# A change to a kernel

A Trainium2 kernel in raw Bass. Each change is traced through the code before it is run; then its result is given, and at the end why.

## The inputs

From the reference program:

~~~python
D_MODEL = 1024
BATCH = 1
SEQ = 256
DEPTH = 1
PLE_DIM = 256
D_FF = 2816
N_HEADS = 8
N_KV_HEADS = 2
HEAD_DIM = 64
HEADS_PER_GROUP = N_HEADS // N_KV_HEADS
NSA_WIDTH = N_HEADS * HEAD_DIM
KV_WIDTH = N_KV_HEADS * HEAD_DIM
S5_WIDTH = D_MODEL - NSA_WIDTH
S5_GROUP = 16
S5_GROUPS = S5_WIDTH // S5_GROUP
S5_STATE = 64
CMP_LEN = 32
CMP_STRIDE = 16
CMP_HIDDEN = 256
SEL_BLOCK = 64
SEL_TOPK = 16
WINDOW = 512
Q_BLOCK = 128
ROPE_THETA = 10000.0
RMS_EPS = 1e-6
NEG = -1e30
BIG = 1e9
IN_COLS = NSA_WIDTH + 6 * KV_WIDTH + 3 * N_HEADS + S5_WIDTH
DEPTH_2 = 2
CTX_LEN = 256
GRID_W = 64
N_BRANCH = 3
BRANCH_W = D_MODEL // 2
RET_HEADS = 4
RET_DK = BRANCH_W // RET_HEADS
DIFF_HEADS = 4
DIFF_DV = BRANCH_W // DIFF_HEADS
DIFF_DQK = DIFF_DV // 2
MLP_GROUPS = 4
MLP_GW = BRANCH_W // MLP_GROUPS
CHUNK = 128
RET_CHUNK = 128
ROPE_BASE = 10000.0
EPS = 1e-6
KV_SIZES = (BRANCH_W, BRANCH_W, BRANCH_W, BRANCH_W)
REST_SIZES = (BRANCH_W,) * 7 + (N_BRANCH * D_MODEL,)
def setup_inputs(seed=0):
    out = dict(first_inputs(seed))
    for name, value in second_inputs(seed + 1).items():
        if name != "x":
            out[name + "_2"] = value
    return out
def setup_inputs(seed=0):
    import zlib
    import numpy as np
    out = dict(_drawn_inputs(seed))
    spreads = {}
    factors = {'norm_mix': 3.14,
     'cmp_pe_k': 8.0,
     'cmp_pe_v': 2.784,
     's5_a_re': 8.0,
     's5_a_im': 2.718,
     's5_log_dt': 2.754,
     's5_b_re': 3.87,
     's5_b_im': 3.838,
     's5_c_re': 3.842,
     's5_c_im': 3.794,
     's5_b_glu': 8.0,
     'norm_ffn2': 2.827,
     'norm_ple': 6.127,
     'g_post_2': 2.675,
     'diff_lambda_q_2': 4.123,
     'diff_lambda_k_2': 8.0}
    for name, (base, spread) in spreads.items():
        noise = np.random.default_rng([zlib.crc32(name.encode()), seed]).standard_normal(out[name].shape)
        drawn = base * np.exp(spread * noise) if base else spread * noise
        out[name] = jnp.asarray(drawn.astype(out[name].dtype))
    for name, factor in factors.items():
        out[name] = (out[name] * factor).astype(out[name].dtype)
    return out
~~~

## The kernel

This version passes the check below. Parts that the changes do not touch are left out, as marked.

~~~python
from contextlib import ExitStack
import numpy as np
import concourse.bass as bass
from concourse import mybir
ACT = mybir.ActivationFunctionType
ALU = mybir.AluOpType
AX_X = mybir.AxisListType.X
F32 = mybir.dt.float32
F32R = mybir.dt.float32r
I32 = mybir.dt.int32
BF16 = mybir.dt.bfloat16
P = 128
AREA = 25472
D = 1024
KT = D // P
T = 256
TT = T // P
FF = 2816
FT = FF // P
UW = 1024
RING = 4
HI = 3
HEADS, HD = 8, 64
NCMP, CLEN, CSTR = 15, 32, 16
NST = 16
BW = 512
# ... lines 27 to 32 stand in the diff
PI2_HI = 6.28125
PI2_LO = float(np.float32(2.0 * np.pi - 6.28125))
MAGIC = float(np.float32(1.5 * 2 ** 23))
LOG2E = float(np.float32(np.log2(np.e)))
LN2_HI = 0.693359375
LN2_LO = float(np.float32(np.log(2.0) - 0.693359375))
TAYLOR = [1.0 / 5040, 1.0 / 720, 1.0 / 120, 1.0 / 24, 1.0 / 6, 0.5, 1.0]
def stream_plan():
    names = []
    def ffn(tag):
        names.extend([(tag, "w1", 0), (tag, "w3", 0)])
        for f in range(FT - 1):
            names.extend([(tag, "w1", f + 1), (tag, "w3", f + 1), (tag, "w2", f)])
        names.append((tag, "w2", FT - 1))
    ffn("ffn1")
    names.extend([("u", j) for j in range(4)] + [("kc",), ("vc",)])
# ... lines 49 to 55 stand in the diff
    names.extend([("plew", c) for c in range(2)] + [("pleg", j) for j in range(KT)])
    for l in range(LAYERS):
        for part in ("dk", "dq"):
            names.extend([(part, l, j) for j in range(4)])
        names.extend([("dv", l, c) for c in range(4)])
        names.extend([("dg", l, j) for j in range(4)])
        for part in ("rk", "rq"):
# ... lines 63 to 66 left out
        names.extend([(part, l, j) for part in ("mu", "mg") for j in range(4)])
# ... lines 68 to 71 left out
UNITS = stream_plan()
UNIT = {name: i for i, name in enumerate(UNITS)}
NU = len(UNITS)
SPLIT_KINDS = ("ffn1", "ffn2", "u", "kc", "vc", "q", "ks", "kw", "vg", "pleg", "dk", "dq", "dv", "dg",
               "rk", "rq", "rv", "rg", "mv", "mu", "mg", "mlog")
SPLIT_UNITS = [name for name in UNITS if name[0] in SPLIT_KINDS]
SPLIT = {name: n for n, name in enumerate(SPLIT_UNITS)}
FU = 3 * FT
LOW = {}
for _name in SPLIT_UNITS:
    _who = "dve" if _name[0] in ("ffn1", "ffn2") else "pool"
# ... lines 83 to 89 stand in the diff
    ("b_im", 512), ("c_re", 512), ("c_im", 512), ("pe", 32), ("w2k", 128), ("w2v", 128),
    ("cos1", 256), ("sin1", 256), ("causal", 128), ("cmask", 32), ("cneg", 32), ("gmask", 2),
]
PACK2 = [
# ... lines 94 to 96 left out
width = lambda parts: sum(n for _, n in parts)
# ... lines 98 to 101 left out
NPK = width(PACK) + max(width(PACK1), width(PACK2))
# ... lines 103 to 138 left out
def head_steps(l):
# ... lines 140 to 144 left out
    slots[11].append(("rot", "rk"))
    slots[12].append(("rot", "rq"))
    for step in range(len(RET[l]) + 2):
# ... lines 148 to 154 stand in the diff
        def sem(name):
            return es.enter_context(nc.semaphore(name))
        pk = sb("pk", [P, NPK])
        def c(name, a=0, b=None):
            off, n = OFF[name]
            return pk[:, off + a:off + (n if b is None else b)]
        with nc.sbuf_tensor("ring", [P, RING, UW], F32) as ring:
            pass
        w_lo = sb("w_lo", [P, RING, UW], F32R)
        w_hi = sb("w_hi", [P, HI, UW], F32R)
# ... lines 165 to 177 stand in the diff
        with nc.sbuf_tensor("hid_hi", [P, 4, T], F32R) as hid_hi, nc.sbuf_tensor("hid_lo", [P, 4, T], F32R) as hid_lo:
            pass
        hid = [hid_hi, hid_lo]
        area = sb("area", [P, AREA])
# ... lines 182 to 192 left out
        bakA = cut(2, 2 * T)
# ... lines 194 to 199 left out
        uT = cut(4, T)
        bT = cut(2, 4, P)
        cneg_re = cut(512)
        cneg_im = cut(512)
        s5v = cut(24, NST)
# ... lines 205 to 220 left out
        bre, bim = (exprob[:, n, :, :].rearrange("p a b -> p (a b)")[:, 0:512] for n in range(2))
# ... lines 222 to 241 left out
        sp = cut(4, 16)
# ... lines 243 to 246 left out
        vn = diffv
        unnormed = diffz
        ps = es.enter_context(nc.psum_tensor("ps", [P, 8 * 512], F32))
# ... lines 250 to 255 stand in the diff
        unit_loaded = [sem(f"unit_loaded{s}") for s in range(RING)]
        units_multiplied = sem("units_multiplied")
        act_evac = sem("act_evac")
        dve_evac = sem("dve_evac")
        dve_step = sem("dve_step")
        act_step = sem("act_step")
        pool_step = sem("pool_step")
        squares_ready = sem("squares_ready")
        sumsq_ready = sem("sumsq_ready")
        rstd_ready = sem("rstd_ready")
        scaled_ready = sem("scaled_ready")
        normed_ready = sem("normed_ready")
        silu_ready = sem("silu_ready")
        hidden_ready = sem("hidden_ready")
        resid_ready = sem("resid_ready")
        masks_ready = sem("masks_ready")
        cs_ready = sem("cs_ready")
        mods_ready = sem("mods_ready")
        stored = sem("stored")
        S = {}
        def s(name):
            if name not in S:
                S[name] = sem(name)
            return S[name]
        EV = {"act": act_evac, "dve": dve_evac}
        def wait_taken(eng, name):
            _, _, who, count = BANK[name]
            eng.wait_ge(EV[who], count)
# ... lines 284 to 287 left out
        def product(eng, *name):
            eng.wait_ge(units_multiplied, UNIT[name] + 1)
        def w_parts(name):
            return w_hi[:, SPLIT[name] % HI, :], w_lo[:, UNIT[name] % RING, :]
        def low_part(eng, name, body=0):
            who, count = LOW[name]
            raw = ring[:, UNIT[name] % RING, :]
# ... lines 295 to 309 stand in the diff
                    sp.wait_ge(units_multiplied, RING * r + (u + 1 - RING))
                    sp.dma_start(ring[:, u, :], stream[RING * r + u]).then_inc(unit_loaded[u], 16)
            for u in range(rounds * RING, NU):
                sp.wait_ge(units_multiplied, u + 1 - RING)
                sp.dma_start(ring[:, u % RING, :], stream[u]).then_inc(unit_loaded[u % RING], 16)
            sp.wait_ge(resid_ready, RESID_BLOCK2 + LAYERS * KT)
            sp.dma_start(out, h[:, :, :]).then_inc(stored, 16)
            sp.wait_ge(stored, 16)
        @block.tensor
        def _(pe):
            def unit(name, rounds=0):
                u = UNIT[name]
                pe.wait_ge(unit_loaded[u % RING], 16 * (u // RING + 1) + 16 * rounds)
                return ring[:, u % RING, :]
            def split_unit(name, body=0):
                who, count = LOW[name]
                pe.wait_ge(lo_ready[who], count + body)
# ... lines 327 to 335 left out
            def sumsq(n, tokens):
                for k in range(KT):
                    pe.wait_ge(squares_ready, KT * n + k + 1)
                    src = (sq if n < 5 else sq2)[:, k, 0:tokens]
                    m = pe.matmul(bank(7, 0, tokens), c("ones"), src, start=(k == 0), stop=(k == KT - 1))
                m.then_inc(sumsq_ready, 1)
            def ffn(tag, n_norm, n_ffn):
                sumsq(n_norm, T)
                def up(f, body=0):
                    for half, w in enumerate(("w1", "w3")):
                        wt = split_unit((tag, w, f), body)
                        for k in range(KT):
                            if f == 0 and half == 0:
                                pe.wait_ge(normed_ready, NORMED[n_norm] + k + 1)
                            m = exact(bank(4 + f % 4, T * half, T), wt, (all_p, slice(P * k, P * k + P)),
                                      hn, (all_p, k, slice(0, T)), k == 0 and half == 0, k == KT - 1)
                        m.then_inc(units_multiplied, 1)
                def down(f, body=0, hidden=0):
                    wt = split_unit((tag, "w2", f), body)
                    pe.wait_ge(hidden_ready, FT * n_ffn + f + 1 + hidden)
                    for j in range(KT):
                        m = exact(bank(j // 2, T * (j % 2), T), wt, (all_p, slice(P * j, P * j + P)),
                                  hid, (all_p, f % 4, all_t), f == 0 and j % 2 == 0, f == FT - 1)
                    m.then_inc(units_multiplied, 1)
                up(0)
                up(1)
                down(0)
                with pe.Fori(0, (FT - 2) // 4) as it:
                    for f in range(1, 5):
                        up(f + 1, 12 * it)
                        down(f, 12 * it, 4 * it)
# ... lines 367 to 372 stand in the diff
                    m = pe.transpose(bank(4 + part, P * j, P), src[:, P * j:P * j + P], c("ident"))
            m.then_inc(s("s5_bt"), 1)
            sumsq(1, T)
            def project(name, first=False, tokens=T, cols=None, n_norm=0, kt=KT, src=None):
                split = name in SPLIT
                wt = split_unit(name) if split else unit(name)
# ... lines 379 to 389 left out
                m.then_inc(units_multiplied, 1)
# ... lines 391 to 401 left out
            for cc_ in range(3):
                wt = split_unit(("vg", cc_))
# ... lines 404 to 409 left out
                m.then_inc(units_multiplied, 1)
# ... lines 411 to 415 left out
            for kv, tag in enumerate(("cmpk", "cmpv")):
                for cc_ in range(4):
                    wt = unit((tag, cc_))
# ... lines 419 to 425 left out
                    m.then_inc(units_multiplied, 1)
# ... lines 427 to 437 left out
            pe.wait_ge(s("roped"), 3)
# ... lines 439 to 448 left out
            def s5_in(i):
                if i == 0:
                    pe.wait_ge(s("s5_b_copied"), 1)
                    wait_taken(pe, ("u", 3))
                    pe.wait_ge(s("roped"), 3)
# ... lines 454 to 494 left out
            def weigh(i):
# ... lines 496 to 499 left out
                col = 5 * 512 + T * (j % 2)
                rows = slice(HD * g, HD * g + HD)
                if i % 4 == 0:
                    pe.matmul(ps[:, col:col + T], vbd[32 * j:32 * j + 32, :], pct[32 * j:32 * j + 32, :],
                              start=True, stop=False, skip_group_check=True)
                vv = P * br + HD * g
                pe.matmul(ps[rows, col:col + T], vtok[:, 0, vv:vv + HD], pt[:, i % 2, 0:2 * P],
# ... lines 507 to 527 stand in the diff
                    s5_out(i - 1)
                if i >= 2:
                    weigh(i - 2)
            for cc_ in range(2):
                wt = unit(("glu", cc_))
                for j in (2 * cc_, 2 * cc_ + 1):
                    bank_free(pe, ("glu", j))
                    if j == 0:
                        pe.wait_ge(s("pt_ready"), NST)
# ... lines 537 to 540 left out
                m.then_inc(units_multiplied, 1)
# ... lines 542 to 547 left out
            for cc_ in range(2):
                wt = unit(("plew", cc_))
# ... lines 550 to 558 left out
                m.then_inc(units_multiplied, 1)
# ... lines 560 to 563 left out
            def project2(name, l, tokens, first=False, src=None):
                split = name in SPLIT
                wt = split_unit(name) if split else unit(name)
# ... lines 567 to 575 left out
                m.then_inc(units_multiplied, 1)
            def project_values(part, l, cc_, tiles):
                wt = split_unit((part, l, cc_))
# ... lines 579 to 585 left out
                m.then_inc(units_multiplied, 1)
# ... lines 587 to 686 left out
            for l in range(LAYERS):
# ... lines 688 to 713 left out
                for g in range(4):
                    n = 4 * l + g
                    if g == 0:
                        wait_taken(pe, ("mv", l, tok // P - 1))
# ... lines 718 to 726 left out
                for f in range(KT):
                    for b in range(3):
                        project2(("mlog", l, b, f), l, tok)
                    for b, o in enumerate((o_ret, o_mlp, o_dif)):
                        if b != 1:
                            wt = unit(("wbo", l, f, b // 2))
# ... lines 733 to 738 left out
                        if b != 0:
                            m.then_inc(units_multiplied, 1)
# ... lines 741 to 746 left out
        def _(act):
            steps = [0]
            def link(ins):
                steps[0] += 1
                ins.then_inc(act_step, 1)
                act.wait_ge(act_step, steps[0])
# ... lines 753 to 756 left out
            def root(n, src, tokens, sumsq_sem, count, width, done, col=0):
                act.wait_ge(sumsq_sem, count)
                link(act.activation(lnr[:, col:col + tokens], src, ACT.Ln, bias=eps[:, 0:1], scale=1.0 / width))
                act.activation(rstd[:, col:col + tokens], lnr[:, col:col + tokens], ACT.Exp, scale=-0.5).then_inc(done, 1)
            done = [0]
            def high_part(name, body=0):
                n, u = SPLIT[name], UNIT[name]
                act.wait_ge(unit_loaded[u % RING], 16 * (u // RING + 1) + 16 // RING * body)
                if n >= HI:
                    act.wait_ge(units_multiplied, UNIT[SPLIT_UNITS[n - HI]] + 1 + body)
# ... lines 767 to 771 left out
            def prepare(name):
                upto = sum(1 for v in SPLIT_UNITS if UNIT[v] <= UNIT[name]) + 2
                while done[0] < min(upto, len(SPLIT_UNITS)) and UNIT[SPLIT_UNITS[done[0]]] <= UNIT[name] + 3:
                    high_parts(1)
            def ffn(tag, n):
                def gate(f, count):
# ... lines 778 to 795 stand in the diff
                act.activation(dst, bank(BANK[name][0], 0, tokens), func, **kw).then_inc(act_evac, 1)
            def hn_high(n):
                for k in range(KT):
                    act.wait_ge(s("norm_full"), KT * n + k + 1)
                    act.activation(hn[0][:, k, 0:T], sq[:, k, 0:T], ACT.Copy).then_inc(s("hn_high"), 1)
            act.wait_ge(consts_loaded, 16 * NC_DMAS)
            act.wait_ge(s("eps_set"), 1)
            squares(0, h, consts_loaded, [16 * NC_DMAS] * KT)
            high_parts(1)
# ... lines 805 to 811 stand in the diff
            squares(1, h, resid_ready, [k // 2 + 1 for k in range(KT)])
            high_parts(1)
            root(1, bank(7, 0, T), T, sumsq_ready, 2, D, rstd_ready)
            hn_high(1)
            high_parts(1)
            for i in range(NST):
# ... lines 818 to 827 stand in the diff
                take(("q", j), zq[:, j, :])
            take(("ks",), zq[:, 4, :])
            take(("kw",), zq[:, 5, :])
            prepare(("vg", 2))
# ... lines 832 to 838 left out
            act.wait_ge(s("roped"), 1)
# ... lines 840 to 864 left out
            for i in range(NST + 2):
                if i < NST:
                    act.wait_ge(s("maxes"), i + 1)
                    act.activation(ex[:, i % 2, 0:P], bank(i % 2, 0, P), ACT.Exp, scale=HD ** -0.5,
                                   bias=stat[:, i % 2, 2:3], accum_out=stat[:, i % 2, 4:5]).then_inc(s("exps"), 1)
                    act.activation(ex[:, i % 2, P:3 * P], bank(i % 2, P, 2 * P), ACT.Exp, scale=HD ** -0.5,
                                   bias=stat[:, i % 2, 3:4], accum_out=stat[:, i % 2, 5:6]).then_inc(s("exps"), 1)
# ... lines 872 to 892 left out
            act.dma_start(pk[:, width(PACK):width(PACK + PACK2)], pack2).then_inc(block2_loaded, 16)
            act.dma_start(hc[:, :, :], ctx_in).then_inc(block2_loaded, 16)
# ... lines 895 to 911 left out
            act.activation(sp[:, 1, :], sp[:, 0, :], ACT.Ln, bias=1.0).then_inc(s("lay_act"), 1)
            act.wait_ge(s("lay_dve"), 1)
            act.activation(sp[:, 3, 0:4], sp[:, 2, 0:4], ACT.Exp).then_inc(s("lay_act"), 1)
# ... lines 915 to 1052 left out
        def _(dve):
            steps = [0]
            def link(ins):
                steps[0] += 1
                ins.then_inc(dve_step, 1)
                dve.wait_ge(dve_step, steps[0])
            tt_, ts, stt = dve.tensor_tensor, dve.tensor_scalar, dve.scalar_tensor_tensor
            def norm(n, gain):
                dve.wait_ge(rstd_ready, n + 1)
                for k in range(KT + 2):
                    if k < KT:
                        stt(sq[:, k, 0:T], h[:, k, :], c(gain, k, k + 1), rstd[:, 0:T], ALU.mult, ALU.mult)\
                            .then_inc(s("norm_full"), 1)
                    if k >= 2:
# ... lines 1067 to 1072 stand in the diff
                    stt(h[:, k, :], h[:, k, :], c("g_final", k, k + 1), rstd[:, 0:T], ALU.mult, ALU.mult).then_inc(resid_ready, 1)
            def ffn(tag, n):
                def gated(f, count):
                    v, hi, lo = sil[:, f % 4, :], hid[0][:, f % 4, :], hid[1][:, f % 4, :]
                    dve.wait_ge(silu_ready, count)
                    tt_(v, v, bank(4 + f % 4, T, T), ALU.mult).then_inc(s("gated"), 1)
                    dve.wait_ge(s("gated"), count)
                    dve.tensor_copy(hi, v).then_inc(s("hid_high"), 1)
# ... lines 1081 to 1163 stand in the diff
                w = b - a
                z = zq[:, a:b, :]
                tmp = t1024[:, 0:T * w].rearrange("p (a b) -> p a b", b=T)
                rot = ps[:, 4 * 512 + T * a:4 * 512 + T * b].rearrange("p (a b) -> p a b", b=T)
                tab = lambda name: c(name).unsqueeze(1).broadcast_to([P, w, T])
                if n > 0:
                    dve.wait_ge(s("roped"), n)
                tt_(tmp, rot, tab("sin1"), ALU.mult)
                link(tt_(z, z, tab("cos1"), ALU.mult))
                tt_(z, z, tmp, ALU.add).then_inc(s("roped"), 1)
# ... lines 1174 to 1183 left out
            for g in range(2):
                ts(vbd[:, HD * g:HD * g + HD], bank(3, 0, HD), c("gmask", g, g + 1), None, ALU.mult).then_inc(s("vbd_ready"), 1)
# ... lines 1186 to 1192 left out
            tt_(flat(csc), flat(csc), each(0), ALU.subtract).then_inc(s("cmp_shifted"), 1)
# ... lines 1194 to 1202 left out
            for i in range(NST + 1):
                if i < NST:
# ... lines 1205 to 1208 left out
                    ts(st[:, 2:4], st[:, 0:2], -HD ** -0.5, None, ALU.mult).then_inc(s("maxes"), 1)
# ... lines 1210 to 1221 left out
                    for part in range(2):
                        v = slice(T * part, T * part + T)
                        dve.tensor_tensor_scan(ws[:, v], s5v[:, R, i:i + 1].broadcast_to([P, T]), zi[:, v], 0.0,
                                               ALU.mult, ALU.add).then_inc(s("s5_scanned"), 1)
# ... lines 1226 to 1229 left out
                        .then_inc(s("factors"), 1)
                if i >= 4 and i % 4 == 0:
                    j = i // 4 - 1
# ... lines 1233 to 1256 stand in the diff
                tt_(h[:, j, :], h[:, j, :], plg[:, j, :], ALU.add).then_inc(resid_ready, 1)
            final_norm()
            dve.wait_ge(block2_loaded, 32)
# ... lines 1260 to 1276 left out
            ts(lay[:, :, 0:16], lay[:, :, 0:16], float(P) ** -0.5, None, ALU.mult).then_inc(s("lay_dve"), 1)
            def rope(part, l):
# ... lines 1279 to 1286 left out
                tt_(z, tmp_c, tmp_s, ALU.add).then_inc(s("roped2"), 1)
            def diff(l, step):
                nd = len(DIFF[l])
                if step < nd:
                    n, (st, hh, qt) = DIFF_AT[l] + step, DIFF[l][step]
                    v = st2[:, n % 2, :]
                    for m_ in range(2):
                        dve.wait_ge(s("scored2"), 2 * n + m_ + 1)
                        link(dve.tensor_reduce(v[:, m_:m_ + 1], bank(4 + m_, T * st, 2 * T - T * st), AX_X, ALU.max))
                        ts(v[:, 2 + m_:3 + m_], v[:, m_:m_ + 1], -HD ** -0.5, None, ALU.mult).then_inc(s("maxes2"), 1)
# ... lines 1297 to 1303 left out
                    stt(aux[:, 4 + n % 2, T * st:2 * T], e1, v[:, 7:8], e0, ALU.mult, ALU.add).then_inc(s("attn2"), 1)
# ... lines 1305 to 1340 left out
            for l in range(LAYERS):
                tok = 2 * T if l == 0 else T
                if l == 0:
                    dve.wait_ge(mods_ready, 1 + 2 * LAYERS)
                dve.wait_ge(rstd_ready, 6 + 2 * l)
                for k in range(KT + 1):
                    for st, x in enumerate((h, hc)):
# ... lines 1348 to 1351 left out
                        if k >= 1:
                            dve.wait_ge(s("hn_high2"), 16 * l + 2 * k + st - 1)
                            stt(hn[1][:, k - 1, v], sq2[:, k - 1, v], mods[:, l, k - 1, st:st + 1],
                                hn[0][:, k - 1, v].bitcast(F32), ALU.add, ALU.subtract).then_inc(s("modulated"), 1)
# ... lines 1356 to 1382 left out
                for f in range(KT):
                    y = ymrg[:, f, 0:tok]
                    for b in range(3):
# ... lines 1386 to 1390 left out
                        if b > 0:
# ... lines 1392 to 1394 left out
                            else:
                                tt_(y, y, t, ALU.add).then_inc(s("merged"), 1)
                dve.wait_ge(rstd_ready, 7 + 2 * l)
                for st in range(tok // T):
                    for k in range(KT):
# ... lines 1400 to 1402 left out
                        tt_(x[:, k, :], x[:, k, :], v, ALU.add).then_inc(resid_ready if st == 0 else s("ctx_ready"), 1)
        @block.gpsimd
        def _(pool):
            steps = [0]
            def link(ins):
                steps[0] += 1
                ins.then_inc(pool_step, 1)
                pool.wait_ge(pool_step, steps[0])
            made = [0]
            def low_until(name, past=0):
                for v in SPLIT_UNITS:
                    who, count = LOW[v]
# ... lines 1415 to 1420 stand in the diff
                    v, k = tab[:, i, :], uT[:, n, :]
                    link(pool.tensor_scalar(v, c("steps"), s5v[:, 6, i:i + 1], 0.25 if n == 0 else 0.0, ALU.mult, ALU.add))
                    link(pool.tensor_scalar(k, v, MAGIC, MAGIC, ALU.add, ALU.subtract))
                    pool.tensor_tensor(v, v, k, ALU.subtract).then_inc(s("turns_ready"), 1)
# ... lines 1425 to 1442 left out
            def decay_tables(l, hh):
# ... lines 1444 to 1453 left out
                pool.tensor_tensor(f, f, b, ALU.add).then_inc(s("decay_masked"), 1)
# ... lines 1455 to 1484 left out
def tiles(w, n_out=None):
    k, n = w.shape
    return w.reshape(k // P, P, n // P, P).transpose(2, 1, 0, 3).reshape(n // P, P, k)
def weight_stream(a):
    f32 = np.float32
    out = np.zeros((NU, P, UW), f32)
    def put(name, v):
        v = v.reshape(P, -1)
        out[UNIT[name]][:, 0:v.shape[1]] = v
    for tag in ("ffn1", "ffn2"):
        w1, w3 = tiles(a[tag + "_w1"][0]), tiles(a[tag + "_w3"][0])
# ... lines 1496 to 1506 left out
    for name, part in (("kc", kc), ("vc", vc), ("ks", ks), ("kw", kw)):
# ... lines 1508 to 1524 left out
    for n in range(2):
        put(("plew", n), ple[4 * n:4 * n + 4].transpose(1, 0, 2))
    for name, v in (("wout", wout), ("pleg", a["w_ple_gate"][0])):
        for j, t in enumerate(tiles(v)):
# ... lines 1529 to 1536 stand in the diff
            if name in ("rv", "dv", "mv"):
                v = part.reshape(KT, P, BW).transpose(1, 0, 2)
                for k in range(4):
                    put((name, l, k), v[:, 2 * k:2 * k + 2])
# ... lines 1541 to 1556 left out
def shape_constants():
# ... lines 1558 to 1560 left out
    for name, head in (("rot64", 64), ("rot128", 128)):
        m = np.zeros((P, P), f32)
        for d in range(P):
            first = d % head < head // 2
# ... lines 1565 to 1581 left out
    v["steps"] = np.tile(t, (P, 1))
# ... lines 1583 to 1586 left out
def small_inputs(a):
    f32 = np.float32
    cols = lambda v: np.asarray(v, f32).reshape(-1, P).T
    wide = lambda v: np.tile(np.asarray(v, f32).reshape(1, -1), (P, 1))
# ... lines 1591 to 1596 left out
    for name, key in (("b_re", "s5_b_re"), ("b_im", "s5_b_im"), ("c_re", "s5_c_re"), ("c_im", "s5_c_im")):
        m = a[key][0] if name[0] == "b" else a[key][0].transpose(0, 2, 1)
        out = np.zeros((2, 64, NST, 2, 16), f32)
        m = m.reshape(NST, 2, 64, 16)
        for g in range(2):
            out[g, :, :, g, :] = m[:, g].transpose(1, 0, 2)
        v[name] = out.reshape(P, 512)
# ... lines 1604 to 1610 stand in the diff
    join = lambda parts: np.ascontiguousarray(np.concatenate([np.asarray(v[n], f32).reshape(P, w) for n, w in parts], axis=1))
    return join(PACK + PACK1), join(PACK2)
def kernel(**inputs):
    import concourse.bacc as bacc
    from concourse.bass_utils import run_bass_kernel_spmd
    a = {k: np.asarray(v) for k, v in inputs.items()}
    by_feature = lambda x: np.ascontiguousarray(x[0].T.reshape(KT, P, T).transpose(1, 0, 2))
# ... lines 1618 to 1623 stand in the diff
        "x_in": by_feature(a["x"]),
        "ctx_in": by_feature(a["ctx_2"]),
    }
# ... lines 1627 to 1633 left out
~~~

## The check

Each version is built for the chip and then run in the instruction-level simulator with its race detector on. The run must end, and the outputs must be finite and agree with the reference within bounds. A version can fail by a data race, a semaphore race, a deadlock, NaN or inf, wrong values, a read of memory that it has not written, or a refusal by the build. The simulator fills memory that was never written with NaN and refuses most reads of bytes that still belong to an earlier tile.

## Change 1, to the kernel above

~~~diff
--- before.py
+++ after.py
@@ -27,6 +27,7 @@
 EPS = 1e-6
 NEG = -1e30
 LAYERS = 2
+MODS = LAYERS * 3 * KT
 LAM_INIT = [0.8 - 0.6 * float(np.exp(-0.3 * l)) for l in range(LAYERS)]
 INV2PI = float(np.float32(1.0 / (2.0 * np.pi)))
 TWO_PI = float(np.nextafter(np.float32(2.0 * np.pi), np.float32(0.0)))
@@ -49,7 +50,6 @@
     names.extend([("q", j) for j in range(4)] + [("ks",), ("kw",)])
     names.extend([("vg", c) for c in range(3)])
     names.extend([("cmpk", c) for c in range(4)] + [("cmpv", c) for c in range(4)])
-    names.extend([("mod", l, f) for l in range(LAYERS) for f in range(3 * KT)])
     names.extend([("glu", c) for c in range(2)])
     names.extend([("wout", j) for j in range(KT)])
     ffn("ffn2")
@@ -83,7 +83,7 @@
     LOW[_name] = (_who, 1 + sum(1 for w, _ in LOW.values() if w == _who))
 PACK = [
     ("g_ffn1", 8), ("g_mix", 8), ("g_ffn2", 8), ("g_ple", 8), ("g_final", 8), ("g_pre", 16), ("g_post", 16),
-    ("b_mod", 48), ("cc", 16), ("pT", 512), ("ident", 128), ("ones", 128), ("rot64", 128), ("steps", 256),
+    ("b_mod", 48), ("pT", 512), ("ident", 128), ("ones", 128), ("rot64", 128), ("steps", 256),
 ]
 PACK1 = [
     ("a_re", 16), ("a_im", 16), ("log_dt", 16), ("s5_d", 4), ("b_glu", 4), ("b_re", 512),
@@ -148,7 +148,7 @@
         slots[16 + step].append(("ret", step))
     return slots
 SLOTS = [head_steps(l) for l in range(LAYERS)]
-def two_block_kernel(nc, stream, pack, pack2, bs_rows, x_in, ctx_in, out):
+def two_block_kernel(nc, stream, mod_stream, cond, pack, pack2, bs_rows, x_in, ctx_in, out):
     with ExitStack() as es:
         def sb(name, shape, dt=F32):
             return es.enter_context(nc.sbuf_tensor(name, shape, dt))
@@ -165,13 +165,21 @@
         bsrow = sb("bsrow", [1, 2 * BW])
         h = sb("h", [P, KT, T])
         hc = sb("hc", [P, KT, T])
-        hn = [sb(f"hn_{part}", [P, KT, 2 * T], F32R) for part in ("hi", "lo")]
+        with nc.sbuf_tensor("cond_at", [P, KT, 2 * T], F32) as cond_at:
+            pass
+        hn_hi = sb("hn_hi", [P, KT, 2 * T], F32R)
+        with nc.sbuf_tensor("mod_at", [P, KT, 2 * T], F32) as mod_at:
+            pass
+        hn_lo = sb("hn_lo", [P, KT, 2 * T], F32R)
+        hn = [hn_hi, hn_lo]
+        quarter = lambda v: v.rearrange("p (a b) -> p a b", a=4)
+        mod_slot = lambda m: mod_at[:, 4 * (m % 2):4 * (m % 2) + 4, T:2 * T]
+        cond_silu = lambda st: cond_at[:, 4 * st:4 * st + 4, T:2 * T]
         lnr = sb("lnr", [P, 2 * T])
         rstd = sb("rstd", [P, 2 * T])
         eps = sb("eps", [P, 1])
         negc = sb("negc", [P, P], BF16)
         idb = sb("idb", [P, P], BF16)
-        cs = sb("cs", [P, KT, 2])
         mods = sb("mods", [P, LAYERS, 3 * KT, 2])
         amp = sb("amp", [P, LAYERS, KT, 2])
         pgate = sb("pgate", [P, LAYERS, KT, 2])
@@ -250,6 +258,7 @@
         def bank(b, a=0, n=512):
             return ps[:, 512 * b + a:512 * b + a + n]
         consts_loaded = sem("consts_loaded")
+        block1_loaded = sem("block1_loaded")
         block2_loaded = sem("block2_loaded")
         hi_ready = sem("hi_ready")
         lo_ready = {"dve": sem("lo_ready_dve"), "pool": sem("lo_ready_pool")}
@@ -295,15 +304,25 @@
             hi, lo = w_parts(name)
             eng.wait_ge(hi_ready, SPLIT[name] + 1 + body)
             eng.tensor_tensor(lo, raw, hi.bitcast(F32), ALU.subtract).then_inc(lo_ready[who], 1)
-        NC_DMAS = 3
+        def load_mod(eng, m, body=0, first=False):
+            if not first:
+                eng.wait_ge(s("mod_used"), m - 1 + body)
+            eng.dma_start(mod_slot(m), mod_stream[m + body]).then_inc(s(f"mod_loaded{m % 2}"), 16)
+        DT, LRE, LIM, R, K, GC, GS, COS, SIN, PR, QI, DEN, CR, CI, TMP = range(15)
+        NC_DMAS = 2
         block = es.enter_context(nc.Block())
         @block.sync
         def _(sp):
             sp.dma_start(h[:, :, :], x_in).then_inc(consts_loaded, 16)
-            sp.dma_start(pk[:, 0:width(PACK + PACK1)], pack).then_inc(consts_loaded, 16)
+            sp.dma_start(pk[:, 0:width(PACK)], pack[:, 0:width(PACK)]).then_inc(consts_loaded, 16)
             for u in range(RING):
                 sp.dma_start(ring[:, u, :], stream[u]).then_inc(unit_loaded[u], 16)
-            sp.dma_start(bsrow[:, :], bs_rows).then_inc(consts_loaded, 16)
+            sp.dma_start(pk[:, width(PACK):width(PACK + PACK1)], pack[:, width(PACK):]).then_inc(block1_loaded, 16)
+            for st in range(2):
+                sp.dma_start(cond_silu(st), cond[:, st]).then_inc(s("cond_loaded"), 16)
+            for m in range(2):
+                load_mod(sp, m, first=True)
+            sp.dma_start(bsrow[:, :], bs_rows).then_inc(block1_loaded, 16)
             rounds = NU // RING
             with sp.Fori(1, rounds) as r:
                 for u in range(RING):
@@ -367,6 +386,7 @@
                 down(FT - 1)
             pe.wait_ge(consts_loaded, 16 * NC_DMAS)
             ffn("ffn1", 0, 0)
+            pe.wait_ge(block1_loaded, 32)
             pe.wait_ge(s("s5_b_ready"), 2)
             for part, src in enumerate((bre, bim)):
                 for j in range(4):
@@ -507,21 +527,10 @@
                           start=False, stop=False, skip_group_check=True)
                 pe.matmul(ps[rows, col + P:col + T], vtok[:, 1, vv:vv + HD], pt[:, i % 2, 2 * P:3 * P],
                           start=False, stop=(br == 1), skip_group_check=True).then_inc(s("weighed"), 1)
-            def modulation(n):
-                l, f = divmod(n, 3 * KT)
-                wt = unit(("mod", l, f))
-                if n == 0:
-                    pe.wait_ge(cs_ready, 1)
-                    pe.wait_ge(s("roped"), 3)
-                for k in range(KT):
-                    m = pe.matmul(bank(4, 2 * n, 2), wt[:, P * k:P * k + P], cs[:, k, :], start=(k == 0), stop=(k == KT - 1))
-                m.then_inc(units_multiplied, 1)
             for i in range(NST + 2):
                 if i < NST:
                     s5_in(i)
                     scores(i)
-                    for n in range(3 * i, 3 * i + 3):
-                        modulation(n)
                 if 1 <= i <= NST:
                     turn(i - 1)
                 if 1 <= i <= NST:
@@ -778,18 +787,24 @@
                     act.wait_ge(units_multiplied, count)
                     act.activation(sil[:, f % 4, :], bank(4 + f % 4, 0, T), ACT.Silu).then_inc(silu_ready, 1)
                 base = SPLIT[tag, "w1", 0]
+                m0 = 26 * n
                 part = lambda m, body=0: high_part(SPLIT_UNITS[base + m], body)
                 part(3)
                 gate(0, UNIT[tag, "w3", 0] + 1)
+                if n == 1:
+                    load_mod(act, m0 + 1)
                 part(4)
                 with act.Fori(0, (FT - 2) // 4) as it:
                     for f in range(1, 5):
                         part(3 * f + 2, 12 * it)
                         gate(f, UNIT[tag, "w3", f] + 1 + 12 * it)
                         part(3 * f + 3, 12 * it)
+                        load_mod(act, m0 + f + 1, 4 * it)
                         part(3 * f + 4, 12 * it)
                 part(FU - 1)
                 gate(FT - 1, UNIT[tag, "w3", FT - 1] + 1)
+                if n == 0:
+                    load_mod(act, 22)
             def take(name, dst, func=ACT.Copy, tokens=T, unit=None, **kw):
                 prepare(unit or name)
                 product(act, *(unit or name))
@@ -805,7 +820,9 @@
             root(0, bank(7, 0, T), T, sumsq_ready, 1, D, rstd_ready)
             hn_high(0)
             high_parts(2)
-            act.activation(cs[:, :, :].rearrange("p a b -> p (a b)"), c("cc"), ACT.Silu).then_inc(cs_ready, 1)
+            act.wait_ge(s("cond_loaded"), 32)
+            for st in range(2):
+                act.activation(cond_silu(st), cond_silu(st), ACT.Silu).then_inc(cs_ready, 1)
             act.wait_ge(s("angle_ready"), 1)
             act.activation(s5v[:, 7:9, :], s5v[:, 5:7, :], ACT.Sin, scale=TWO_PI).then_inc(s("angle_sin"), 1)
             ffn("ffn1", 0)
@@ -818,10 +835,9 @@
                 act.wait_ge(s("turns_ready"), 2 * i + 2)
                 act.activation(costab[:, i, :], costab[:, i, :], ACT.Sin, scale=TWO_PI)
                 act.activation(sintab[:, i, :], sintab[:, i, :], ACT.Sin, scale=TWO_PI).then_inc(s("tables_ready"), 1)
-                if i % 4 == 3 and i < 12:
-                    prepare(("u", i // 4))
+                if i % 4 == 3:
                     take(("u", i // 4), uT[:, i // 4, :])
-            take(("u", 3), uT[:, 3, :])
+                    load_mod(act, 23 + i // 4)
             take(("kc",), zq[:, 6, :])
             take(("vc",), vcT)
             for j in range(4):
@@ -1067,6 +1083,20 @@
                         dve.wait_ge(s("hn_high"), KT * n + k - 1)
                         tt_(hn[1][:, k - 2, 0:T], sq[:, k - 2, 0:T], hn[0][:, k - 2, 0:T].bitcast(F32), ALU.subtract)\
                             .then_inc(normed_ready, 1)
+            def modulation(m, body=0):
+                dve.wait_ge(s(f"mod_loaded{m % 2}"), 16 * (m // 2 + 1) + 8 * body)
+                if m == 0:
+                    dve.wait_ge(cs_ready, 2)
+                else:
+                    dve.wait_ge(s("mod_used"), m + body)
+                out_at = lambda st: mods[:, :, :, :].rearrange("p l f s -> p (l f s)")[:, bass.ds(2 * (m + body) + st, 1)]
+                stt(quarter(lnr[:, :].bitcast(BF16)), mod_slot(m), 1.0, cond_silu(0), ALU.mult, ALU.mult,
+                    accum_out=out_at(0)).then_inc(s("mod_half"), 1)
+                dve.wait_ge(s("mod_half"), m + 1 + body)
+                stt(mod_slot(m), mod_slot(m), 1.0, cond_silu(1), ALU.mult, ALU.mult, accum_out=out_at(1)).then_inc(s("mod_used"), 1)
+            def low_parts(tag, *which):
+                for m in which:
+                    low_part(dve, SPLIT_UNITS[SPLIT[tag, "w1", 0] + m])
             def final_norm():
                 dve.wait_ge(rstd_ready, 5)
                 for k in range(KT):
@@ -1081,83 +1111,40 @@
                     dve.wait_ge(s("hid_high"), count)
                     tt_(lo, v, hi.bitcast(F32), ALU.subtract).then_inc(hidden_ready, 1)
                 base = SPLIT[tag, "w1", 0]
+                m0 = 26 * n
                 part = lambda m, body=0: low_part(dve, SPLIT_UNITS[base + m], body)
-                for m in range(4):
-                    part(m)
+                part(2)
+                part(3)
                 gated(0, FT * n + 1)
                 part(4)
+                modulation(m0)
                 with dve.Fori(0, (FT - 2) // 4) as it:
                     for f in range(1, 5):
                         part(3 * f + 2, 12 * it)
                         gated(f, FT * n + f + 1 + 4 * it)
                         part(3 * f + 3, 12 * it)
+                        modulation(m0 + f, 4 * it)
                         part(3 * f + 4, 12 * it)
                 part(FU - 1)
                 gated(FT - 1, FT * n + FT)
+                modulation(m0 + FT - 1)
                 product(dve, tag, "w2", FT - 1)
                 for m in range(4):
                     hh = h[:, 2 * m:2 * m + 2, :].rearrange("p a b -> p (a b)")
                     stt(hh, bank(m), 0.5, hh, ALU.mult, ALU.add).then_inc(resid_ready, 1)
-            col = lambda n: s5v[:, n, :]
-            def exact_exp(dst, src):
-                x, n, f, q, e = (col(k) for k in (16, 17, 18, 19, 20))
-                link(ts(x, src, -87.0, 88.0, ALU.max, ALU.min))
-                link(ts(n, x, LOG2E, MAGIC, ALU.mult, ALU.add))
-                link(ts(n, n, MAGIC, None, ALU.subtract))
-                link(stt(f, n, -LN2_HI, x, ALU.mult, ALU.add))
-                link(stt(f, n, -LN2_LO, f, ALU.mult, ALU.add))
-                link(ts(q, f, TAYLOR[0], None, ALU.mult))
-                for k in TAYLOR[1:]:
-                    link(stt(q, q, k, f, ALU.add, ALU.mult))
-                link(ts(e.bitcast(I32), n, 127.0, None, ALU.add))
-                link(ts(e.bitcast(I32), e.bitcast(I32), 23, None, ALU.logical_shift_left))
-                link(stt(dst, q, 1.0, e, ALU.add, ALU.mult))
             dve.memset(eps[:, :], EPS).then_inc(s("eps_set"), 1)
             dve.wait_ge(consts_loaded, 16 * NC_DMAS)
+            low_parts("ffn1", 0)
+            norm(0, "g_ffn1")
+            low_parts("ffn1", 1)
+            ffn("ffn1", 0)
             dve.tensor_copy(negc[:, :], c("causal")).then_inc(masks_ready, 1)
             dve.tensor_copy(idb[:, :], c("ident")).then_inc(masks_ready, 1)
-            norm(0, "g_ffn1")
-            DT, LRE, LIM, R, K, GC, GS, COS, SIN, PR, QI, DEN, CR, CI, TMP = range(15)
-            exact_exp(col(DT), c("log_dt"))
-            link(tt_(col(LRE), c("a_re"), col(DT), ALU.mult))
-            link(tt_(col(LIM), c("a_im"), col(DT), ALU.mult))
-            link(ts(col(K), col(LIM), INV2PI, MAGIC, ALU.mult, ALU.add))
-            link(ts(col(K), col(K), MAGIC, None, ALU.subtract))
-            link(stt(col(GS), col(K), -PI2_HI, col(LIM), ALU.mult, ALU.add))
-            link(stt(col(GS), col(K), -PI2_LO, col(GS), ALU.mult, ALU.add))
-            link(ts(col(GS), col(GS), INV2PI, None, ALU.mult))
-            link(ts(col(GS), col(GS), 0.5, -0.5, ALU.min, ALU.max))
-            link(ts(col(GC), col(GS), 0.25, None, ALU.add))
-            link(ts(col(K), col(GC), MAGIC, MAGIC, ALU.add, ALU.subtract))
-            tt_(col(GC), col(GC), col(K), ALU.subtract).then_inc(s("angle_ready"), 1)
-            exact_exp(col(R), col(LRE))
-            dve.wait_ge(s("angle_sin"), 1)
-            link(tt_(col(PR), col(R), col(COS), ALU.mult))
-            link(ts(col(PR), col(PR), 1.0, None, ALU.subtract))
-            link(tt_(col(QI), col(R), col(SIN), ALU.mult))
-            link(tt_(col(DEN), c("a_re"), c("a_re"), ALU.mult))
-            link(tt_(col(TMP), c("a_im"), c("a_im"), ALU.mult))
-            link(tt_(col(DEN), col(DEN), col(TMP), ALU.add))
-            link(dve.reciprocal(col(DEN), col(DEN)))
-            for dst, x, y, op in ((CR, PR, QI, ALU.add), (CI, QI, PR, ALU.subtract)):
-                link(tt_(col(dst), col(x), c("a_re"), ALU.mult))
-                link(tt_(col(TMP), col(y), c("a_im"), ALU.mult))
-                link(tt_(col(dst), col(dst), col(TMP), op))
-                link(tt_(col(dst), col(dst), col(DEN), ALU.mult))
-            wide = lambda v: v.rearrange("p (a b) -> p a b", b=32)
-            over = lambda n: col(n).unsqueeze(2).broadcast_to([P, NST, 32])
-            t512 = bakA[:, 0, :]
-            for dst, x, y, op in ((bre, "b_re", "b_im", ALU.subtract), (bim, "b_im", "b_re", ALU.add)):
-                link(tt_(wide(dst), wide(c(x)), over(CR), ALU.mult))
-                link(tt_(wide(t512), wide(c(y)), over(CI), ALU.mult))
-                tt_(dst, dst, t512, op).then_inc(s("s5_b_ready"), 1)
-                dve.wait_ge(s("s5_b_ready"), 1 if dst is bre else 2)
-            link(ts(cneg_re, c("c_re"), -1.0, None, ALU.mult))
-            link(ts(cneg_im, c("c_im"), -1.0, None, ALU.mult))
-            ffn("ffn1", 0)
             dve.wait_ge(s("s5_bt"), 1)
             dve.tensor_copy(bT.rearrange("p a b c -> p (a b c)"), ps[:, 4 * 512:6 * 512]).then_inc(s("s5_b_copied"), 1)
             norm(1, "g_mix")
+            for m in range(22, 26):
+                modulation(m)
             dve.wait_ge(s("rotated"), 1)
             t1024 = sq[:, 0:2, :].rearrange("p a b -> p (a b)")
             for n, (a, b) in enumerate(((6, 7), (4, 6), (0, 4))):
@@ -1233,24 +1220,25 @@
                     dve.wait_ge(s("s5_y"), i)
                     stt(yg[:, j, :], uT[:, j, :], c("s5_d", j, j + 1), bank(7, T * (j % 2), T), ALU.mult, ALU.add)\
                         .then_inc(s("s5_y_taken"), 1)
-            product(dve, "mod", LAYERS - 1, 3 * KT - 1)
-            mv = mods[:, :, :, :].rearrange("p l f s -> p (l f) s")
-            tt_(mv, bank(4, 0, 96).rearrange("p (f s) -> p f s", s=2), c("b_mod").unsqueeze(2).broadcast_to([P, 48, 2]),
-                ALU.add).then_inc(mods_ready, 1)
-            dve.wait_ge(mods_ready, 1)
-            for l in range(LAYERS):
-                gp = lambda name: c(name, KT * l, KT * l + KT).unsqueeze(2).broadcast_to([P, KT, 2])
-                stt(amp[:, l, :, :], mods[:, l, KT:2 * KT, :], 1.0, gp("g_pre"), ALU.add, ALU.mult).then_inc(mods_ready, 1)
-                tt_(pgate[:, l, :, :], mods[:, l, 2 * KT:3 * KT, :], gp("g_post"), ALU.mult).then_inc(mods_ready, 1)
             for j in range(4):
                 wait_taken(dve, ("glu", j))
                 tt_(oT[:, 4 + j, :], yg[:, j, :], sg[:, j, :], ALU.mult).then_inc(s("s5_out"), 1)
             for j in range(KT):
                 product(dve, "wout", j)
                 tt_(h[:, j, :], h[:, j, :], bank(BANK["wout", j][0], 0, T), ALU.add).then_inc(dve_evac, 1)
+            low_parts("ffn2", 0)
             norm(2, "g_ffn2")
+            low_parts("ffn2", 1)
             ffn("ffn2", 1)
             norm(3, "g_ple")
+            dve.wait_ge(s("mod_used"), MODS)
+            mv = mods[:, :, :, :].rearrange("p l f s -> p (l f) s")
+            tt_(mv, mv, c("b_mod").unsqueeze(2).broadcast_to([P, 48, 2]), ALU.add).then_inc(mods_ready, 1)
+            dve.wait_ge(mods_ready, 1)
+            for l in range(LAYERS):
+                gp = lambda name: c(name, KT * l, KT * l + KT).unsqueeze(2).broadcast_to([P, KT, 2])
+                stt(amp[:, l, :, :], mods[:, l, KT:2 * KT, :], 1.0, gp("g_pre"), ALU.add, ALU.mult).then_inc(mods_ready, 1)
+                tt_(pgate[:, l, :, :], mods[:, l, 2 * KT:3 * KT, :], gp("g_post"), ALU.mult).then_inc(mods_ready, 1)
             for j in range(KT):
                 wait_taken(dve, ("pleg", j))
                 link(tt_(plg[:, j, :], plg[:, j, :], pwp[:, j, :], ALU.mult))
@@ -1415,6 +1403,58 @@
                     if who == "pool" and count > made[0] and UNIT[v] <= UNIT[name] + past:
                         low_part(pool, v)
                         made[0] = count
+            tt_, ts, stt = pool.tensor_tensor, pool.tensor_scalar, pool.scalar_tensor_tensor
+            col = lambda n: s5v[:, n, :]
+            def exact_exp(dst, src):
+                x, n, f, q, e = (col(k) for k in (16, 17, 18, 19, 20))
+                link(ts(x, src, -87.0, 88.0, ALU.max, ALU.min))
+                link(ts(n, x, LOG2E, MAGIC, ALU.mult, ALU.add))
+                link(ts(n, n, MAGIC, None, ALU.subtract))
+                link(stt(f, n, -LN2_HI, x, ALU.mult, ALU.add))
+                link(stt(f, n, -LN2_LO, f, ALU.mult, ALU.add))
+                link(ts(q, f, TAYLOR[0], None, ALU.mult))
+                for k in TAYLOR[1:]:
+                    link(stt(q, q, k, f, ALU.add, ALU.mult))
+                link(ts(e.bitcast(I32), n, 127.0, None, ALU.add))
+                link(ts(e.bitcast(I32), e.bitcast(I32), 23, None, ALU.logical_shift_left))
+                link(stt(dst, q, 1.0, e, ALU.add, ALU.mult))
+            pool.wait_ge(block1_loaded, 32)
+            exact_exp(col(DT), c("log_dt"))
+            link(tt_(col(LRE), c("a_re"), col(DT), ALU.mult))
+            link(tt_(col(LIM), c("a_im"), col(DT), ALU.mult))
+            link(ts(col(K), col(LIM), INV2PI, MAGIC, ALU.mult, ALU.add))
+            link(ts(col(K), col(K), MAGIC, None, ALU.subtract))
+            link(stt(col(GS), col(K), -PI2_HI, col(LIM), ALU.mult, ALU.add))
+            link(stt(col(GS), col(K), -PI2_LO, col(GS), ALU.mult, ALU.add))
+            link(ts(col(GS), col(GS), INV2PI, None, ALU.mult))
+            link(ts(col(GS), col(GS), 0.5, -0.5, ALU.min, ALU.max))
+            link(ts(col(GC), col(GS), 0.25, None, ALU.add))
+            link(ts(col(K), col(GC), MAGIC, MAGIC, ALU.add, ALU.subtract))
+            tt_(col(GC), col(GC), col(K), ALU.subtract).then_inc(s("angle_ready"), 1)
+            exact_exp(col(R), col(LRE))
+            pool.wait_ge(s("angle_sin"), 1)
+            link(tt_(col(PR), col(R), col(COS), ALU.mult))
+            link(ts(col(PR), col(PR), 1.0, None, ALU.subtract))
+            link(tt_(col(QI), col(R), col(SIN), ALU.mult))
+            link(tt_(col(DEN), c("a_re"), c("a_re"), ALU.mult))
+            link(tt_(col(TMP), c("a_im"), c("a_im"), ALU.mult))
+            link(tt_(col(DEN), col(DEN), col(TMP), ALU.add))
+            link(pool.reciprocal(col(DEN), col(DEN)))
+            for dst, x, y, op in ((CR, PR, QI, ALU.add), (CI, QI, PR, ALU.subtract)):
+                link(tt_(col(dst), col(x), c("a_re"), ALU.mult))
+                link(tt_(col(TMP), col(y), c("a_im"), ALU.mult))
+                link(tt_(col(dst), col(dst), col(TMP), op))
+                link(tt_(col(dst), col(dst), col(DEN), ALU.mult))
+            wide = lambda v: v.rearrange("p (a b) -> p a b", b=32)
+            over = lambda n: col(n).unsqueeze(2).broadcast_to([P, NST, 32])
+            t512 = uT[:, 2:4, :].rearrange("p a b -> p (a b)")
+            for dst, x, y, op in ((bre, "b_re", "b_im", ALU.subtract), (bim, "b_im", "b_re", ALU.add)):
+                link(tt_(wide(dst), wide(c(x)), over(CR), ALU.mult))
+                link(tt_(wide(t512), wide(c(y)), over(CI), ALU.mult))
+                tt_(dst, dst, t512, op).then_inc(s("s5_b_ready"), 1)
+                pool.wait_ge(s("s5_b_ready"), 1 if dst is bre else 2)
+            link(ts(cneg_re, c("c_re"), -1.0, None, ALU.mult))
+            link(ts(cneg_im, c("c_im"), -1.0, None, ALU.mult))
             pool.wait_ge(s("angle_ready"), 1)
             for i in range(NST):
                 for n, tab in enumerate((costab, sintab)):
@@ -1529,8 +1569,6 @@
             put((name, j), t)
     order = ["rk", "rv", "dk", "dv", "rq", "rg", "dq", "dg", "mu", "mv", "mg"]
     for l in range(LAYERS):
-        for f, t in enumerate(tiles(a["w_mod_2"][l])):
-            put(("mod", l, f), t)
         w = a["w_in_2"][l]
         for n, name in enumerate(order):
             part = w[:, BW * n:BW * n + BW]
@@ -1604,7 +1642,6 @@
     v["pe"] = np.concatenate([a[k][0].reshape(16, P).T for k in ("cmp_pe_k", "cmp_pe_v")], axis=1)
     for name, key in (("w2k", "cmp_wk2"), ("w2v", "cmp_wv2")):
         v[name] = a[key][0].reshape(2, P, HD).transpose(1, 0, 2).reshape(P, P)
-    v["cc"] = np.stack([a["c_2"][0].reshape(KT, P).T, a["c_ctx_2"].reshape(KT, P).T], axis=2).reshape(P, 16)
     v["lamq"], v["lamk"], v["ret_logit"] = wide(a["diff_lambda_q_2"]), wide(a["diff_lambda_k_2"]), wide(a["ret_decay_logit_2"])
     v["wsT"] = a["mlp_w_s_2"].transpose(3, 0, 1, 2).reshape(P, 2 * 4 * P)
     v["pT"] = a["p"][0, 0].T.reshape(2, P, T).transpose(1, 0, 2).reshape(P, 2 * T)
@@ -1618,6 +1655,8 @@
     pack, pack2 = small_inputs(a)
     arrays = {
         "stream": weight_stream(a),
+        "mod_stream": np.ascontiguousarray(a["w_mod_2"].transpose(0, 2, 1)).reshape(MODS, P, 4, T),
+        "cond": np.tile(np.stack([a["c_2"][0], a["c_ctx_2"]]).reshape(1, 2, 4, T), (P, 1, 1, 1)),
         "pack": pack,
         "pack2": pack2,
         "bs_rows": np.ascontiguousarray(a["mlp_b_s_2"].reshape(1, 2 * BW)),
~~~

### Trace

1. Hunks in order.
- `MODS` = 48. The 48 `("mod", l, f)` units leave the stream, and `cc` leaves `PACK`.
- The signature gains `mod_stream` and `cond`.
- `cond_at` and `mod_at` are allocated under `hn_hi` and `hn_lo`; `cs` goes.
- New semaphores are `block1_loaded`, `mod_loaded0/1`, `mod_used`, `mod_half` and `cond_loaded`. `NC_DMAS` goes from 3 to 2, and the pack load is split in two.
- PE waits on `block1_loaded` and loses its `modulation`.
- ACT issues `load_mod` in both ffns and in the table loop, and applies Silu to the cond tiles.
- DVE gains `modulation` (`lnr` as bf16 scratch, `accum_out` into `mods`) and `low_parts`, and loses the S5 setup. The masks move after ffn1, and the mods finish moves after `norm(3)`.
- Pool gains the S5 setup, with `uT[:, 2:4]` as scratch.
- The host builds `mod_stream` and `cond`.

2. Are all 48 indices loaded and used once? `modulation` runs m=0, then 1..20 in the loop (f=1..4, 4·it, it=0..4), then 21; 22..25 after `norm(1)`; then 26, 27..46 and 47. Loads: SP 0 and 1; ffn1 loop `m0 + f + 1` gives 2..5 up to 18..21; then 22; table loop 23..26; ffn2 27, then 28..47. Each appears once, and `mod_used` ends at 48 = `MODS`.

3. Slot reuse. Load m waits `mod_used >= m - 1 + body`, so modulation m-2, the slot's last user, has finished. The reader waits `16 * (m // 2 + 1) + 8 * body`. For m=1 it wants 16, for m=5 (f=1, it=1) 16+32=48, which is the third load of slot 1, and for m=17 16+128=144, the ninth. For m=47 (`m0 + FT - 1`) it wants 16·24=384. Load m cannot start before load m-2 was consumed, so two DMAs never fill one count together, the case the Trainium skill's page "DMA: Bandwidth & Descriptors" warns of. Closed.

4. Could ACT and DVE block each other in ffn1? At f ACT does `part(3f+2)`, `gate(f)`, `part(3f+3)`, then `load_mod(f+1)`, which waits for modulation f-1. DVE runs that in trip f-1 after low part 3f, whose high part ACT made in trip f-1. Modulation f-1 needs load f-1, issued two trips earlier. The first case, load 2, waits for modulation 0, which needs `cs_ready` 2, issued by ACT before ffn1. Last: load 22 waits `mod_used` 21, so modulation 20, the last loop trip. No cycle.

5. Table loop: i=3 loads 23 (needs modulation 21), i=7 loads 24 (22), i=11 loads 25 (23), i=15 loads 26 (24). DVE runs 22..25 after `norm(1)`, and ACT's `hn_high(1)` precedes the loop. DVE stalls until i=11, where ACT needs `("u", 2)` multiplied; that product comes from PE with Pool low parts, and DVE's `s5_b_copied` and `norm(1)` are already issued. Bank waits for "u" are left out; nothing printed closes a cycle. Load 27 waits `mod_used` 26, met before ffn2.

6. Does `take(("u", 0), uT[:, 0, :])` at i=3 clash with Pool's `k = uT[:, n, :]`? `take` waits for u0's product, PE for its Pool low part through `lo_ready`. Pool's printed program sets up S5 and the tables; the low-part calls lie in lines left out after the table loop. The change moves neither the table loop nor the low-part calls. `t512` in `uT[:, 2:4]` is finished (`s5_b_ready` 2) before `turns_ready`, so ACT's writes of u2 and u3 come after it. Closed on the printed order.

7. `lnr` as scratch. Is ACT reading or writing it meanwhile? Modulations 0..21 follow `norm(0)`, which waited `rstd_ready` 1, set by the `Exp` that reads `lnr`. The next `root(1)` waits on a sum whose squares wait `resid_ready`, raised by DVE after modulation 21 and its `mod_half` wait. Modulations 22..25 follow `rstd_ready` 2; the ffn2 ones lie between `norm(2)` and the residual that feeds root 3. Within DVE, each first write after modulation 0 waits for `mod_used`, so writes to `lnr` do not overlap. 512 fp32 are 1024 bf16, matching 4×256.

8. Aliases. `mod_slot` and `cond_silu` use only columns T:2T of `hn_lo` and `hn_hi`; `hn_high` and `norm` use 0:T. Block 2 writes 2T columns only after DVE passed `mod_used` 48. Closed by `dve.wait_ge(s("mod_used"), MODS)`.

9. Who loads each constant before its new reader? Pool waits only `block1_loaded` 32, yet reads `c("steps")`, in `PACK`. Pool waits `angle_sin`, raised by ACT after `consts_loaded`; ordered. DVE copies `c("causal")`, in `PACK1`, with only `consts_loaded` 32 of its own. ACT enters ffn1 after `angle_ready`, which Pool raises after `block1_loaded`, and DVE's `gated` waits `silu_ready`. Ordered. PE waits for `block1_loaded` itself.

10. S5 results. DVE reads `s5v[:, R, ...]` in the scan; Pool linked R before `s5_b_ready`, PE waits for that and raises `s5_bt`, on which DVE waits. ACT's `Sin` into 7:9 is between `angle_ready` and `angle_sin`. Pool's own read-after-writes in the setup all pass `link`.

11. Are Pool's new operations legal? All operands are SBUF: `pk`, `s5v`, area. `scalar_tensor_tensor`, `reciprocal` and an int32 `logical_shift_left` now run there. The Trainium skill describes raw-bit shifts for VectorE and does not say whether Pool takes the int32 shift, nor that it refuses. No printed line settles it; this remains an open risk of a build refusal.

12. DVE `stt` with `accum_out`: two SBUF inputs starting at partition 0, fp32 accumulator target, one column at `2 * (m + body) + st`. The first half writes bf16 to a discarded output. Whether the builder objects to that pair is not settled by the code. Host: `w_mod_2` transposed to [2, 3072, 1024] and reshaped gives row l·24+f, partition p, 1024 contraction terms; `cond` has the same order. `mods` flattened (l f s) matches 2m+s.

13. Low parts. `low_parts("ffn1", 0)` needs `hi_ready` 1, made by ACT's `high_parts(1)` before root 0. Part 1 follows the norm, and ACT makes it after `hn_high(0)`. Part order 0, 1, 2, 3 keeps `LOW` counts. For ffn2, part 0 before `norm(2)` needs ACT's high part before `hn_high(2)`; that line is left out, while the two printed norms both have `high_parts(1)` before `root`.

14. Removed waits. `product(dve, "mod", ...)` guarded only the bank 4 read, which is gone; `s5_in` keeps its own `roped` 3 wait. `mods_ready` still reaches 5. The stream loses 48 units, 12 full ring rounds, and all counts come from `UNIT`.

15. Weighing: no race, cycle or stale read follows from the printed lines. The remaining doubt is first a refusal over Pool's int32 shift or the accumulating `stt`, then the unseen ACT order before ffn2. The riskiest new access is the DMA into `mod_slot(m)`, closed by `eng.wait_ge(s("mod_used"), m - 1 + body)`. The forecast is a pass, with moderate confidence.

Verdict before the run: it passes the check (chance of passing: 60 in 100).

### Result

The version was refused by the build.

~~~text
ValueError: I-11394: Engine Pool is invalid for TensorScalarPtr instruction. Must be DVE. A scalar_tensor_tensor runs only on the Vector engine (DVE), and the compiler refuses the program. Use nc.vector.scalar_tensor_tensor
  line 1669, in kernel: two_block_kernel(nc, *args, out)
  line 1392, in two_block_kernel: @block.gpsimd
  line 1422, in _: exact_exp(col(DT), c("log_dt"))
  line 1413, in exact_exp: link(stt(f, n, -LN2_HI, x, ALU.mult, ALU.add))
~~~

## Trying a fix

The message refuses Pool for a `scalar_tensor_tensor`. Its lines 1422 and 1413 are the first `exact_exp(col(DT), c("log_dt"))` and, inside it, `link(stt(f, n, -LN2_HI, x, ALU.mult, ALU.add))`. The change set this off by binding `stt` to `pool.scalar_tensor_tensor`. Each of two `exact_exp` calls uses it 2 + 6 + 1 times and two `GS` lines use it too, 20 instructions in all. A repair can give Pool the same arithmetic in permitted, linked instructions; one helper serves every call, with `TMP` free until `DEN` is formed. The same slip stands at `pool.reciprocal`, which Pool lacks, so DVE can invert `DEN` between two semaphores. The int32 shift is likely another: the Trainium skill's DVE scalar-operand page describes it for Vector. Multiplying by 2^23 gives the same bits.

~~~diff
--- before.py
+++ after.py
@@ -1138,4 +1138,6 @@
             norm(0, "g_ffn1")
             low_parts("ffn1", 1)
+            dve.wait_ge(s("den_ready"), 1)
+            dve.reciprocal(s5v[:, DEN, :], s5v[:, DEN, :]).then_inc(s("den_inverted"), 1)
             ffn("ffn1", 0)
             dve.tensor_copy(negc[:, :], c("causal")).then_inc(masks_ready, 1)
@@ -1404,6 +1406,9 @@
                         low_part(pool, v)
                         made[0] = count
-            tt_, ts, stt = pool.tensor_tensor, pool.tensor_scalar, pool.scalar_tensor_tensor
+            tt_, ts = pool.tensor_tensor, pool.tensor_scalar
             col = lambda n: s5v[:, n, :]
+            def stt(dst, src, k, other, first, second):
+                link(ts(col(TMP), src, k, None, first))
+                return tt_(dst, col(TMP), other, second)
             def exact_exp(dst, src):
                 x, n, f, q, e = (col(k) for k in (16, 17, 18, 19, 20))
@@ -1416,6 +1421,5 @@
                 for k in TAYLOR[1:]:
                     link(stt(q, q, k, f, ALU.add, ALU.mult))
-                link(ts(e.bitcast(I32), n, 127.0, None, ALU.add))
-                link(ts(e.bitcast(I32), e.bitcast(I32), 23, None, ALU.logical_shift_left))
+                link(ts(e.bitcast(I32), n, 127.0, 8388608.0, ALU.add, ALU.mult))
                 link(stt(dst, q, 1.0, e, ALU.add, ALU.mult))
             pool.wait_ge(block1_loaded, 32)
@@ -1439,6 +1443,6 @@
             link(tt_(col(DEN), c("a_re"), c("a_re"), ALU.mult))
             link(tt_(col(TMP), c("a_im"), c("a_im"), ALU.mult))
-            link(tt_(col(DEN), col(DEN), col(TMP), ALU.add))
-            link(pool.reciprocal(col(DEN), col(DEN)))
+            tt_(col(DEN), col(DEN), col(TMP), ALU.add).then_inc(s("den_ready"), 1)
+            pool.wait_ge(s("den_inverted"), 1)
             for dst, x, y, op in ((CR, PR, QI, ALU.add), (CI, QI, PR, ALU.subtract)):
                 link(tt_(col(dst), col(x), c("a_re"), ALU.mult))
~~~

No Pool setup line keeps a fused, reciprocal or shift instruction. Each helper pair is linked before `TMP` is written again. DVE waits for `den_ready` after `norm(0)`; Pool then needs only `angle_sin`, which ACT raises before `ffn1`, so no cycle forms. With n from -126 to 127, (n + 127) times 2^23 is exact and below 2^31. Two semaphores are added. The remaining risks are the int32 conversion and an ordering fault that the refusal hid. Chance of passing: 66 in 100.

The patched version passed the check.

The pass confirms that the four hunks together clear the build and the checks; the patched version was not run on a chip. This is a cure. No printed run tests `pool.reciprocal` or Pool's shift, so "which Pool lacks" is unsupported. The three hunks that replace them, two for the reciprocal and one for the shift, are not proven needed. "Pool then needs only `angle_sin`" is false: it needs `block1_loaded` first. DVE now waits before `ffn("ffn1", 0)` for a `DEN` formed after `angle_sin`, an order that the change did not have; the reciprocal leaves Pool.

## Why change 1 failed

The deciding rule comes from the message: a `scalar_tensor_tensor` runs only on DVE, whatever memory its operands lie in. Before the change these lines stood in the DVE block with `stt` bound to `dve.scalar_tensor_tensor`, which protected them. The order of the setup and its waits played no part in the refusal.

On a chip. The build refuses this version, so no program exists and nothing reaches a chip.

The trace in hindsight. Step 11 went wrong. It wrote "`scalar_tensor_tensor`, `reciprocal` and an int32 `logical_shift_left` now run there", then weighed only the shift and passed over the other two after noting that all operands are SBUF. Memory reach was checked; whether Pool takes the operation was not. The printed code showed a reason for doubt: `stt` was bound only as `dve.scalar_tensor_tensor`, while the Pool computations printed before the change are `tensor_tensor` and `tensor_scalar`.

Step 15 then put the refusal risk on the shift or "the accumulating `stt`", which runs on DVE and still stands in the patched version. The patched version no longer has the shift, so its legality on Pool stays untested. The forecast of a pass was false.

To carry over. When a block of code moves from DVE to Pool by rebinding its helpers, check each operation by name against what Pool accepts, not only the memory of its operands; `scalar_tensor_tensor` is refused there.
